# A change to a kernel

A Trainium2 kernel in Tile. Each change is traced through the code before it is run; then its result is given, and at the end why.

## The inputs

From the reference program:

~~~python
D_MODEL = 1024
BATCH = 1
SEQ = 512
DEPTH = 2
GRID_W = 64
CTX_LEN = 256
EPS = 1e-6
F_MIN = 1e-6
A_HEAD_DIM = 128
A_HEADS = D_MODEL // (2 * A_HEAD_DIM)
A_WIDTH = A_HEADS * A_HEAD_DIM
HGRN_CHUNK = 64
B_GROUPS = 4
B_WIDTH = D_MODEL - A_WIDTH
B_GROUP_DIM = B_WIDTH // B_GROUPS
B_CHUNK = 128
EV_IN = 5 * A_WIDTH + 2 * B_WIDTH
C_WIDTH = D_MODEL // 4
C_GROUPS = 4
C_GROUP_DIM = C_WIDTH // C_GROUPS
MLA_V_DIM = 128
MLA_HEADS = (D_MODEL - C_WIDTH) // MLA_V_DIM
MLA_NOPE = 128
MLA_ROPE = 64
MLA_QK = MLA_NOPE + MLA_ROPE
Q_LORA = 384
KV_LORA = 256
OD_IN = C_WIDTH + Q_LORA + KV_LORA + MLA_ROPE
ROPE_THETA = 10000.0
ATTN_BLOCK = 128
D_FF = 2816
CONV_W = 3
kernel_name = 'hybrid_flow_backbone'
~~~

The reference program's inputs, by name, type and shape:

~~~text
x: float32 [1, 512, 1024]
c: float32 [1, 1024]
ctx: float32 [1, 256, 1024]
c_ctx: float32 [1024]
ada_w: float32 [2, 1024, 6144]
ada_b: float32 [2, 6144]
norm_mix_w: float32 [2, 1024]
norm_ffn_w: float32 [2, 1024]
ev_w_in: float32 [1, 1024, 3584]
ev_lb_logits: float32 [1, 2, 512]
ev_onorm_w: float32 [1, 128]
ev_vnorm_w: float32 [1, 4, 128]
ev_ws: float32 [1, 4, 128, 128]
ev_bs: float32 [1, 4, 128]
ev_w_out: float32 [1, 1024, 1024]
od_w_in: float32 [1, 1024, 960]
od_qa_norm_w: float32 [1, 384]
od_w_qb: float32 [1, 384, 1152]
od_kva_norm_w: float32 [1, 256]
od_w_kvb: float32 [1, 256, 1536]
od_q_norm_w: float32 [1, 192]
od_k_norm_w: float32 [1, 192]
od_w_out: float32 [1, 1024, 1024]
ffn_w_up: float32 [2, 1024, 5632]
ffn_conv_w: float32 [2, 3, 2816]
ffn_conv_b: float32 [2, 2816]
ffn_w_down: float32 [2, 2816, 1024]
~~~

## The kernel

This version passes the check below. Parts that the changes do not touch are left out, as marked.

~~~python
import math
from collections import deque
from contextlib import ExitStack
import numpy as np
import concourse.bass as bass
import concourse.tile as tile
from concourse import mybir
from concourse._compat import with_exitstack
F32 = mybir.dt.float32
F32R = mybir.dt.float32r
I32 = mybir.dt.int32
U8 = mybir.dt.uint8
AF = mybir.ActivationFunctionType
ALU = mybir.AluOpType
AX = mybir.AxisListType
PSUM = bass.MemoryType.PSUM
P = 128
D = 1024
KD = D // P
NL = 512
NCX = 256
NT = NL + NCX
EPS = 1e-6
F_MIN = 1e-6
D_FF = 2816
NFF = D_FF // P
NH_A = 4
NH = 6
NFQ = 258
SEGS = ((NCX, NL), (0, NCX))
FF_GROUPS = ((3, 3, 3, 3, 3, 3, 4), (2, 4, 4, 4, 4, 4))
FF_PLAIN = (2, 3)
PROD_ON_V = ((2,), (0, 1, 2, 3))
PROD_OWN = ((6,), (0, 4, 5, 6))
PROD_UNITS = ((0,), (1, 2, 3), (4,), (5,), (6,))
PROD_USE = (0, 1, 2, 3, 4, 5, 6)
PROD_FIRST = (0, 1, 2, 3, 4, 5, 6)
def _ff_per(layer, g):
    return 8 // FF_GROUPS[layer][g]
def prod_order(layer, t):
    return PROD_FIRST if t == FF_PLAIN[layer] else PROD_USE
# ... lines 42 to 88 left out
def _ffn_chunks(layer):
    o = []
    groups, starts, seq = _ff_order(layer)
    for kind, i, *cs in seq:
        if kind == "up":
            o.append((f"up{layer}", i))
            o.append((f"up{layer}", NFF + i))
        else:
            for r in range(2 if i == len(groups) - 1 and layer == 0 else 1):
                o += [(f"down{layer}_{i}", c) for c in cs[0]]
    return o
def _ktile(w, c0, n):
    k = w.shape[0] // P
    return w[:, c0:c0 + n].reshape(k, P, n).transpose(1, 0, 2).reshape(P, k * n)
# ... lines 103 to 153 left out
CHUNK_F = {"ev_in": 1024, "ev_v": 1024, "ev_vp": 1024, "ev_out": 1024, "od_out": 1024, "up0": 1024,
# ... lines 155 to 159 left out
VEC = {}
# ... lines 161 to 166 left out
NVEC = _n
def cols(a):
    a = np.asarray(a).reshape(-1, P)
    return a.T
# ... lines 171 to 187 left out
NMSK = 5 * 32 + P
# ... lines 189 to 204 left out
NCST = P + 1
# ... lines 206 to 236 left out
def chunk_offsets():
    off = {}
    n = 0
    for key in chunk_order():
        if key not in off:
            off[key] = n
            n += P * CHUNK_F[key[0]]
    return off
class _Stream:
    def __init__(self, nc, w, raw_pool, hl_pool, order, offs, split, last_pool, sums):
# ... lines 247 to 252 left out
        while i < len(order):
            kind, t = order[i]
            if kind[:2] == "up" and FF_PLAIN[int(kind[2:])] <= t < NFF:
                for u in PROD_UNITS:
                    self.units.append((i, u))
# ... lines 258 to 265 left out
    def raw_own(self, key):
        return key[0] == "up1" and key[1] >= NFF + FF_PLAIN[1]
    def load(self, n):
        while self.n_dma < len(self.order):
# ... lines 270 to 277 left out
            else:
                t = self.raw_pool.tile([P, f], F32, tag="raw", name="raw")
# ... lines 280 to 283 left out
    def prep(self):
# ... lines 285 to 287 left out
        if u is None:
# ... lines 289 to 291 left out
            h = self.hl_pool.tile([P, f], F32R, tag="w", name="wh")
            l = self.hl_pool.tile([P, f], F32R, tag="w", name="wl")
# ... lines 294 to 297 left out
        else:
# ... lines 299 to 302 left out
            for j in u:
# ... lines 304 to 308 left out
                else:
                    w_ = self.hl_pool.tile([P, 1024], F32R, tag="w", name="wp")
# ... lines 311 to 318 left out
    def products(self, layer, u, g, v, ts):
        V, S, G = self.nc.vector, self.nc.scalar, self.nc.gpsimd
# ... lines 321 to 336 left out
    def ready(self):
        if self.n_unit == len(self.units):
            return False
        i, u = self.units[self.n_unit]
        used = sum(self.live.values())
        if u is None:
            return used <= 4 if any(len(k) == 3 for k in self.live) else len(self.live) < 2
        own = PROD_OWN[int(self.order[i][0][2:])]
        return used + len([j for j in u if j not in own]) <= 6 and not self.own & set(u)
    def next(self, key):
        assert self.items[self.pos] == key, (self.items[self.pos], key)
        if self.pos:
            k = self.items[self.pos - 1]
            self.live.pop(k)
            self.own -= set(k[2:])
        while key not in self.hl:
            self.prep()
        while self.ready():
            self.prep()
        self.pos += 1
        self.load(2 if self.part is None else 3)
        return self.hl.pop(key)
@with_exitstack
def backbone(ctx: ExitStack, tc, w, xt, ada, vec, cst, msk, rop, wst, bs, pew, out):
    nc = tc.nc
    V, S, G, T = nc.vector, nc.scalar, nc.gpsimd, nc.tensor
    cp = ctx.enter_context(tc.tile_pool(name="const", bufs=1))
    sm = ctx.enter_context(tc.tile_pool(name="small", bufs=4))
    wraw = ctx.enter_context(tc.tile_pool(name="wraw", bufs=3))
    whl = ctx.enter_context(tc.tile_pool(name="whl", bufs=6))
    tp = ctx.enter_context(tc.tile_pool(name="tmp", bufs=3))
    pp = ctx.enter_context(tc.tile_pool(name="psum", bufs=1, space=PSUM))
    def bank(tag):
        tag = "mm" if tag == "mm" else "aux"
        return pp.tile([P, 512], F32, tag=tag, name=tag, bufs=4)
    vt = cp.tile([P, NVEC], F32, name="vt")
    ct = cp.tile([P, NCST], F32, name="ct")
# ... lines 374 to 377 left out
    def vcol(name, j=0, n=1):
        o, wd = VEC[name]
        return vt[:, o + j:o + j + n]
    mods = [cp.tile([P, 48, 2], F32, name=f"mods{l}") for l in range(2)]
    xlp = ctx.enter_context(tc.tile_pool(name="xlp", bufs=1))
    lb = cp.tile([P, 8], F32, name="lb")
    omlb = cp.tile([P, 8], F32, name="omlb")
    sc_pad = cp.tile([P, KD, 32], F32, name="sc_pad")
    def rsqrt(v, y, n):
        with tc.high_priority(200):
            t = sm.tile([P, n], F32, tag=f"rst{n}", name="rst", bufs=1 if n > 64 else 2)
            yi, vi = y.bitcast(I32), v.bitcast(I32)
            V.tensor_scalar(yi, vi, 1, None, op0=ALU.logical_shift_right)
            V.tensor_scalar(yi, yi, -1, 0x5F3759DF, op0=ALU.mult, op1=ALU.add)
            for _ in range(3):
                V.tensor_tensor(t[:], v, y, op=ALU.mult)
                V.scalar_tensor_tensor(t[:], t[:], -0.5, y, op0=ALU.mult, op1=ALU.mult)
                V.scalar_tensor_tensor(y, t[:], 1.5, y, op0=ALU.add, op1=ALU.mult)
# ... lines 396 to 407 left out
    def split(kind, raw, h, l):
        S.copy(h, raw)
        e = G if kind in on_pool else V
        e.tensor_tensor(l, raw, h.bitcast(F32), op=ALU.subtract)
    on_pool = {"dft_c", "ev_v", "qb_a", "qb_b", "kvb_k", "kvb_v", "od_out", "ev_out", "dft_t", "down0_3", "od_f", "od_q", "od_kv", "ev_in", "ev_vp", "up0", "up1"}
    on_pool |= {f"down{l}_{g}" for l in range(2) for g in range(len(FF_GROUPS[l]) - 1)} | {"down1_3"}
    ws = _Stream(nc, w, wraw, whl, chunk_order(), chunk_offsets(), split, lambda l, dt=F32R: last_pool[l](dt),
                 lambda l, n: sum_pool[l](n))
    def mm3(ps, a, b, first, last):
        T.matmul(ps, a[0], b[0], start=first, stop=False)
        T.matmul(ps, a[0], b[1], start=False, stop=False)
        T.matmul(ps, a[1], b[0], start=False, stop=last)
    bg = {"gla": deque(), "ada": deque(), "sum": deque()}
    def advance(kind):
        q = bg[kind]
        while q:
            try:
                next(q[0])
                return True
            except StopIteration:
                q.popleft()
        return False
    def drain(kind):
        while advance(kind):
            pass
    n_tick = [0]
    def tick():
        n_tick[0] += 1
        advance("gla")
        if n_tick[0] % 2:
            advance("ada")
    l0 = ExitStack()
    ap_ = l0.enter_context(tc.tile_pool(name="adap", bufs=3))
    sp = l0.enter_context(tc.tile_pool(name="slots", bufs=10))
    lx = ExitStack()
    xcp = lx.enter_context(tc.tile_pool(name="xcp", bufs=1, side="right"))
    spx = lx.enter_context(tc.tile_pool(name="slotsx", bufs=8, side="right"))
    l0c = l0.enter_context(tc.tile_pool(name="l0c", bufs=1))
    mk = l0c.tile([P, NMSK], U8, name="mk")
    wstt = l0c.tile([P, 512], F32, tag="sum0", name="wstt")
    bsb = l0c.tile([P, 512], F32, tag="sum1", name="bsb")
    ada_raw = {}
    ada_seq = [(l, g, k, hf if l or g else 1 - hf) for l in range(2) for g in range(3) for k in range(KD)
               for hf in range(2)]
    ada_n = [0]
    def ada_load(upto):
        while ada_n[0] < min(upto, len(ada_seq)):
            i = ada_n[0]
            if i < 8:
                t = spx.tile([P, 1024], F32, tag="X", name="ada_t")
            elif i < 13:
                t = sp.tile([P, 1024], F32, tag="S", name="ada_t")
            else:
                t = ada_late(i) if i >= 64 else ap_.tile([P, 1024], F32, tag="ada", name="ada_t")
            nc.sync.dma_start(t[:], ada[ada_seq[i]])
            ada_raw[i] = t
            ada_n[0] += 1
    def ada_group(l, g, rest):
        base = (l * 3 + g) * 16
        ps = bank("ad")
        for k in range(KD):
            for hf in range(2):
                i = base + 2 * k + hf
                ada_load(i + 1)
                t = ada_raw.pop(i)
                for j in range(2):
                    q = 2 * hf + j
                    T.matmul(ps[32 * q:32 * q + 32, :], sc_pad[:, k, :], t[:, j * 512:(j + 1) * 512],
                             start=(k == 0), stop=(k == KD - 1))
            ada_load(min(base + 2 * k + 5, 64 if base < 64 else 96))
            for _ in range(rest):
                yield
        asb = tp.tile([P, 512], F32, tag="t2k", name="asb")
        S.copy(asb[:], ps[:])
        pt = bank("ad")
        for b in range(4):
            T.transpose(pt[:, b * P:(b + 1) * P], asb[:, b * P:(b + 1) * P], ident)
        o = mods[l][:, g * 16:(g + 1) * 16, :].rearrange("p (j b) c -> p b j c", b=4)
        i0 = pt[:].rearrange("p (b j r) -> p b j r", b=4, r=32)[:, :, :, 0:2]
        i1 = vcol("ada_b", l * 48 + g * 16, 16).rearrange("p (j b) -> p b j", b=4).unsqueeze(3)
        for b in range(4):
            V.tensor_tensor(o[:, b], i0[:, b], i1[:, b].to_broadcast([P, 4, 2]), op=ALU.add)
        yield
    class Norm:
        def __init__(self, x, n):
            self.x, self.n = x, n
            self.acc = tp.tile([P, n], F32, tag=f"acc{n}", name="acc", bufs=1)
        def add(self, k):
            x = self.x(k)
            if k == 0:
                S.activation(self.acc[:], x, AF.Square)
                return
            t = tp.tile([P, self.n], F32, tag="t2k", name="sq")
            S.activation(t[:], x, AF.Square)
            V.tensor_tensor(self.acc[:], self.acc[:], t[:], op=ALU.add)
        def stats(self, *more):
            ps = bank("sc")
            rows = []
            for m in (self,) + more:
                m.row = len(rows)
                rows += [m.acc[:, r * P:(r + 1) * P] for r in range(m.n // P)]
            n = len(rows)
            for r, a in enumerate(rows):
                T.matmul(ps[:, r:r + 1], a, ones, start=True, stop=True)
            v = tp.tile([P, n], F32, tag="nv", name="nv", bufs=1)
            self.y = tp.tile([P, n], F32, tag=f"ny{self.n}", name="ny", bufs=1)
            V.tensor_scalar(v[:], ps[:, 0:n], 1.0 / D, EPS, op0=ALU.mult, op1=ALU.add)
            rsqrt(v[:], self.y[:], n)
            for m in more:
                m.y = self.y
        def spread(self):
            self.r = bank("sc")
            for r in range(self.n // P):
                T.matmul(self.r[:, r * P:(r + 1) * P], self.y[:, self.row + r:self.row + r + 1].to_broadcast([P, P]),
                         ident,
                         start=True, stop=True)
        def modulate(self, k, w1, sh, dst):
            n = self.n
            t = tp.tile([P, n], F32, tag="t2k", name="mt")
            V.scalar_tensor_tensor(t[:], self.x(k), w1, self.r[:, 0:n], op0=ALU.mult, op1=ALU.mult)
            S.activation(dst[0], t[:], AF.Identity, bias=sh)
            V.scalar_tensor_tensor(dst[1], t[:], sh, dst[0].bitcast(F32), op0=ALU.add, op1=ALU.subtract)
    def scale_vec(name, l, which, dst):
        sc = mods[l][:, which * 8:which * 8 + 8, :]
        nw = vcol(name, l * 8, 8).unsqueeze(2).to_broadcast([P, 8, 2])
        V.scalar_tensor_tensor(dst, sc, 1.0, nw, op0=ALU.add, op1=ALU.mult)
    def xseg(s):
        return (lambda k: xl[:, k, :]) if s == 0 else (lambda k: xc[:, k, :])
    def load_x():
        xl = xlp.tile([P, KD, NL], F32, tag="xl", name="xl")
        xc = xcp.tile([P, KD, NCX], F32, tag="xc", name="xc")
        for h in range(2):
            k = slice(4 * h, 4 * h + 4)
            nc.sync.dma_start(xl[:, k, :], xt[k, :, NCX:NT].rearrange("k p t -> p k t"))
        nc.sync.dma_start(xc[:], xt[:, :, 0:NCX].rearrange("k p t -> p k t"))
        return xl, xc
    x0 = [sp.tile([P, 2, NT], F32, tag="S", name="x0") for _ in range(KD // 2)]
    for k in range(KD):
        (nc.sync if k % 2 == 0 else nc.scalar).dma_start(x0[k // 2][:, k % 2, :], xt[k])
    ada_load(2)
    ws.load(1)
    ada_load(6)
    ws.load(3)
    ada_load(16)
    def x0seg(s):
        a, n = SEGS[s]
        return lambda k: x0[k // 2][:, k % 2, a:a + n]
    warm = bank("sc")
    for _ in range(36):
        T.matmul(warm[:, 0:P], ident, ident, start=True, stop=True)
    norms = [Norm(x0seg(s), SEGS[s][1]) for s in range(2)]
    for k in range(KD):
        for s in (1, 0):
            norms[s].add(k)
    w1 = cp.tile([P, 4, 8, 2], F32, name="w1")
    def xslot(dt=F32R):
        return sp.tile([P, 2, NT], dt, tag="S", name="slot")
    def xtile():
        return spx.tile([P, 2, NT], F32R, tag="X", name="xt")
    def sl(t, s):
        a, n = SEGS[s]
        return (t[:, 0, a:a + n], t[:, 1, a:a + n])
    quart = sm.tile([P, 2], F32, tag="quart", name="quart", bufs=1)
    V.tensor_tensor(quart[:], ident[:, 0:2], ident[:, 32:34], op=ALU.add)
    for q in (2, 3):
        V.tensor_tensor(quart[:], quart[:], ident[:, 32 * q:32 * q + 2], op=ALU.add)
    def first_mods(j):
        ps = bank("ad")
        for hf in (1, 0):
            t = ada_raw.pop(2 * j + 1 - hf)
            for k in range(KD):
                q = 32 * (k % 4)
                T.matmul(ps[q:q + 32, hf * P:(hf + 1) * P], sc_pad[:, k, :], t[:, k * P:(k + 1) * P],
                         start=k < 4, stop=k >= 4)
        a = tp.tile([P, 2, P], F32, tag="t2k", name="fm")
        S.copy(a[:].rearrange("p a b -> p (a b)"), ps[:, 0:2 * P])
        yield
        for hf in (1, 0):
            o = ps[:, 2 * P + 2 * hf:2 * P + 2 * hf + 2]
            T.matmul(o, a[:, hf, :], quart[:], start=True, stop=True)
            V.tensor_scalar(mods[0][:, 8 * hf + j, :], o, vcol("ada_b", 8 * hf + j), None, op0=ALU.add)
        V.scalar_tensor_tensor(w1[:, 0, j, :], mods[0][:, 8 + j, :], 1.0, vcol("nmix", j).to_broadcast([P, 2]),
                               op0=ALU.add, op1=ALU.mult)
        yield
    def first_x(j):
        x = xtile()
        for s in (1, 0):
            norms[s].modulate(j, w1[:, 0, j, s:s + 1], mods[0][:, j, s:s + 1], sl(x, s))
        X.append(x)
    AH = 2
    X = []
    pv = [bank("mm") for _ in range(4)] + [bank("sc") for _ in range(2)]
    rall = sp.tile([P, NT], F32, tag="S", name="rall")
    with tc.manual_schedule(engines={mybir.EngineType.PE}):
        norms[0].stats(norms[1])
        ahead = [first_mods(j) for j in range(KD)]
        next(ahead[0])
        next(ahead[0])
        for s in (1, 0):
            a, n = SEGS[s]
            norms[s].spread()
            V.tensor_copy(rall[:, a:a + n], norms[s].r[:, 0:n])
            norms[s].r = rall[:, a:a + n]
        first_x(0)
        next(ahead[1])
        next(ahead[1])
        for kk in range(4):
            wh, wl = ws.next(("ev_v", kk))
            for j in range(2):
                k = 2 * kk + j
                if k + 1 < KD:
                    first_x(k + 1)
                for c in range(6):
                    if c in (2, 4) and k + AH < KD:
                        next(ahead[k + AH])
                    a = (X[k][:, 0, c * P:(c + 1) * P], X[k][:, 1, c * P:(c + 1) * P])
                    mm3(pv[c][:], a, (wh[:, j * 512:(j + 1) * 512], wl[:, j * 512:(j + 1) * 512]),
                        k == 0, k == KD - 1)
    vv = [sp.tile([P, 3, 512], F32, tag="S", name="vv") for _ in range(2)]
    for l, g in ((0, 1), (0, 2), (1, 0)):
        bg["ada"].append(ada_group(l, g, 3))
    for c in range(6):
        S.copy(vv[c // 3][:, c % 3, :], pv[c][:])
    mk0 = sp.tile([P, NMSK], F32, tag="S", name="mk0")
    nc.scalar.dma_start(mk0[:], msk)
    G.tensor_copy(mk[:], mk0[:])
    nc.scalar.dma_start(wstt[:], wst)
    nc.scalar.dma_start(bsb[:], bs.to_broadcast([P, 512]))
    vtile = lambda c, h: vv[c // 3][:, c % 3, h * P:(h + 1) * P]
    def proj(key, src):
        wh, wl = ws.next(key)
        ps = (bank("mm"), bank("mm"))
        for k in range(KD):
            a = (wh[:, k * P:(k + 1) * P], wl[:, k * P:(k + 1) * P])
            for s in range(2):
                mm3(ps[s][:, 0:SEGS[s][1]], a, sl(src[k], s), k == 0, k == KD - 1)
            tick()
        return ps
    def gla(h, QG, FF, Y):
        q, sg = QG[:, 0, :], QG[:, 1, :]
        QQ, KK, SC = qk[:, 0:2, :], qk[:, 2:4, :], scr[:]
        def pick(a, off, dims):
            return bass.AP(a.tensor, a.offset + off, [list(a.ap[0])] + dims)
        V.tensor_scalar(KK, FF[:], -1.0, 1.0, op0=ALU.mult, op1=ALU.add)
        G.tensor_tensor(SC[:, 1, :], KK[:, 0, :], KK[:, 1, :], op=ALU.add)
        V.tensor_tensor(QQ[:, 0, :], q, FF[:, 1, :], op=ALU.mult)
        V.tensor_tensor(QQ[:, 1, :], q, FF[:, 0, :], op=ALU.mult)
        yield
        yield
        near = tp.tile([P, 6, 32], F32, tag="nv", name="near", bufs=1)
        def blocks(rhs):
            ps = bank("sc")
            for c in range(6):
                for u in range(4):
                    a = c * P + 32 * u
                    T.matmul(ps[32 * u:32 * u + 32, c * 32:c * 32 + 32], SC[:, 1, a:a + 32], rhs(a),
                             start=True, stop=True)
            return ps[:, 0:192].rearrange("p (c t) -> p c t", c=6)
        S.copy(near[:], blocks(lambda a: q[:, a:a + 32]))
        def merge_k(m):
            S.copy(SC[:, 1, :].rearrange("p (b h m) -> p b h m", h=2, m=m),
                   pick(KK, 0, [[2 * m, NT // (2 * m)], [NT + m, 2], [1, m]]))
        merge_k(1)
        yield
        yield
        for lv in range(7):
            m = 1 << lv
            nb = NT // (2 * m)
            dd = [[2 * m, nb], [NT + m, 2], [1, m]]
            if lv < 5:
                dims = [[2 * m, 16 // m], [NT + m, 2], [1, m]]
                ps = blocks(lambda a: pick(QQ, a, dims))
                V.copy_predicated(near[:], mk[:, 32 * lv:32 * lv + 32].unsqueeze(1).to_broadcast([P, 6, 32]), ps)
            else:
                dims = [[2 * m, P // (2 * m)], [NT + m, 2], [1, m]]
                for s, (a0, n) in enumerate(SEGS):
                    ps = bank("sc")
                    nj = n // P
                    for j in range(nj):
                        T.matmul(ps[:, j * P:(j + 1) * P], SC[:, 1, a0 + j * P:a0 + (j + 1) * P],
                                 pick(QQ, a0 + j * P, dims), start=True, stop=True)
                    if lv == 5:
                        S.copy(SC[:, 0, a0:a0 + n], ps[:, 0:n])
                    else:
                        V.copy_predicated(SC[:, 0, a0:a0 + n].rearrange("p (c t) -> p c t", c=nj),
                                          mk[:, 160:160 + P].unsqueeze(1).to_broadcast([P, nj, P]),
                                          ps[:, 0:n].rearrange("p (c t) -> p c t", c=nj))
                if lv == 5:
                    for u in range(4):
                        r = slice(32 * u, 32 * u + 32)
                        S.copy(SC[r, 0, :].rearrange("p (c t) -> p c t", c=6)[:, :, r], near[r])
            qa = pick(QQ, 0, dd)
            V.tensor_tensor(qa, qa, pick(FF[:], NT + m, [[2 * m, nb], [-(NT + m), 2], [0, m]]), op=ALU.mult)
            ka = pick(KK, 0, dd)
            V.tensor_tensor(ka, ka, pick(FF[:], m, [[2 * m, nb], [NT - m, 2], [0, m]]), op=ALU.mult)
            ta = pick(FF[:], 0, [[NT, 2], [2 * m, nb]])
            V.tensor_tensor(ta, ta, pick(FF[:], m, [[NT, 2], [2 * m, nb]]), op=ALU.mult)
            if lv < 6:
                merge_k(2 * m)
            yield
            yield
        tot = sm.tile([P, 2, 6], F32, tag="tot", name="tot")
        V.tensor_copy(tot[:], pick(FF[:], 0, [[NT, 2], [P, 6]]))
        seqs = ((0, 1, 2, 3, 4, 5), (1, 0, 5, 4, 3, 2))
        items = [(d, i, seqs[d][i]) for d in range(2) for i in range(5)]
        KT = FF[:].rearrange("p a b -> p (a b)")
        for g0 in range(0, 10, 4):
            grp = items[g0:g0 + 4]
            ps = bank("st")
            for j, (d, i, c) in enumerate(grp):
                T.transpose(ps[:, j * P:(j + 1) * P], KK[:, d, c * P:(c + 1) * P], ident)
            S.copy(KT[:, g0 * P:(g0 + len(grp)) * P], ps[:, 0:len(grp) * P])
            yield
        st = KK.rearrange("p a b -> p (a b)")
        for g0 in range(0, 10, 4):
            grp = items[g0:g0 + 4]
            ps = bank("st")
            for j, (d, i, c) in enumerate(grp):
                T.matmul(ps[:, j * P:(j + 1) * P], KT[:, (g0 + j) * P:(g0 + j + 1) * P], vtile(c, h),
                         start=True, stop=True)
            for j, (d, i, c) in enumerate(grp):
                e = g0 + j
                if i == 0:
                    V.tensor_copy(st[:, e * P:(e + 1) * P], ps[:, j * P:(j + 1) * P])
                else:
                    V.scalar_tensor_tensor(st[:, e * P:(e + 1) * P], st[:, (e - 1) * P:e * P], tot[:, d, c:c + 1],
                                           ps[:, j * P:(j + 1) * P], op0=ALU.mult, op1=ALU.add)
            yield
        ss = sm.tile([P, 6], F32, tag="ss", name="ss")
        rr = sm.tile([P, 6], F32, tag="rr", name="rr")
        po = []
        for s, (a0, n) in enumerate(SEGS):
            ps = bank("sc")
            for j in range(n // P):
                c = a0 // P + j
                o = ps[:, j * P:(j + 1) * P]
                more = [(d, seqs[d].index(c)) for d in range(2) if seqs[d].index(c) > 0]
                T.matmul(o, SC[:, 0, c * P:(c + 1) * P], vtile(c, h), start=True, stop=not more)
                for x, (d, i) in enumerate(more):
                    e = d * 5 + i - 1
                    T.matmul(o, QQ[:, 1 - d, c * P:(c + 1) * P], st[:, e * P:(e + 1) * P],
                             start=False, stop=x == len(more) - 1)
            for j in range(n // P):
                c = a0 // P + j
                junk = tp.tile([P, P], F32, tag="t2k", name="junk")
                S.activation(junk[:], ps[:, j * P:(j + 1) * P], AF.Square, accum_out=ss[:, c:c + 1])
            po.append(ps)
            yield
        V.tensor_scalar(ss[:], ss[:], 1.0 / P, EPS, op0=ALU.mult, op1=ALU.add)
        rsqrt(ss[:], rr[:], 6)
        for s, (a0, n) in enumerate(SEGS):
            nj = n // P
            V.tensor_tensor(SC[:, 1, a0:a0 + n].rearrange("p (c t) -> p c t", c=nj),
                            po[s][:, 0:n].rearrange("p (c t) -> p c t", c=nj),
                            rr[:, a0 // P:a0 // P + nj].unsqueeze(2).to_broadcast([P, nj, P]), op=ALU.mult)
        yield
        Y[h] = xslot()
        for s, (a0, n) in enumerate(SEGS):
            ps = bank("sc")
            for j in range(n // P):
                c = a0 + j * P
                T.transpose(ps[:, j * P:(j + 1) * P], SC[:, 1, c:c + P], ident)
            V.scalar_tensor_tensor(q[:, a0:a0 + n], ps[:, 0:n], vcol("onorm"), sg[:, a0:a0 + n],
                                   op0=ALU.mult, op1=ALU.mult)
            yh, yl = sl(Y[h], s)
            S.copy(yh, q[:, a0:a0 + n])
            G.tensor_tensor(yl, q[:, a0:a0 + n], yh.bitcast(F32), op=ALU.subtract)
        yield
    Y = [None] * KD
    qk = xlp.tile([P, 4, NT], F32, tag="xl", name="qk")
    scr = xcp.tile([P, 2, NT], F32, tag="xc", name="scr")
    for h in range(NH_A):
        QG = xslot(F32)
        FF = xslot(F32)
        for part in (0, 2, 3, 4):
            ps = proj(("ev_in", part * 4 + h), X)
            for s, (a0, n) in enumerate(SEGS):
                p_ = ps[s][:, 0:n]
                if part in (0, 4):
                    d = QG[:, 0 if part == 0 else 1, a0:a0 + n]
                    S.activation(d, p_, AF.Sigmoid)
                    V.tensor_tensor(d, p_, d, op=ALU.mult)
                else:
                    dr = part - 2
                    d = FF[:, dr, a0:a0 + n]
                    S.activation(d, p_, AF.Sigmoid)
                    j = dr * 4 + h
                    V.tensor_scalar(d, d, omlb[:, j:j + 1], lb[:, j:j + 1], op0=ALU.mult, op1=ALU.add)
                    V.tensor_scalar(d, d, F_MIN, None, op0=ALU.max)
        drain("gla")
        bg["gla"].append(gla(h, QG, FF, Y))
    vp = [sp.tile([P, 3, 512], F32, tag="S", name="vp") for _ in range(2)]
    ms = sm.tile([P, 24], F32, tag="ms", name="ms")
    mr = sm.tile([P, 24], F32, tag="mr", name="mr")
    for r in range(2):
        pv = [bank("mm") for _ in range(3)]
        for kk in range(4):
            wh, wl = ws.next(("ev_vp", kk))
            for c in range(3):
                for j in range(2):
                    k = 2 * kk + j
                    t0 = (3 * r + c) * P
                    a = (X[k][:, 0, t0:t0 + P], X[k][:, 1, t0:t0 + P])
                    mm3(pv[c][:], a, (wh[:, j * 512:(j + 1) * 512], wl[:, j * 512:(j + 1) * 512]),
                        k == 0, k == KD - 1)
                tick()
        for c in range(3):
            S.activation(vp[r][:, c, :], pv[c][:], AF.Gelu_apprx_tanh)
            t = tp.tile([P, 512], F32, tag="t2k", name="vsq")
            S.activation(t[:], vp[r][:, c, :], AF.Square)
            e = (3 * r + c) * 4
            V.tensor_reduce(ms[:, e:e + 4], t[:].rearrange("p (g d) -> p g d", g=4), axis=AX.X, op=ALU.add)
    V.tensor_scalar(ms[:], ms[:], 1.0 / P, EPS, op0=ALU.mult, op1=ALU.add)
    rsqrt(ms[:], mr[:], 24)
# ... lines 822 to 825 left out
    for g in range(4):
        ps = proj(("ev_in", 20 + g), X)
        U = xcp.tile([P, 2, NT], F32, tag="xc", name="U")
# ... lines 829 to 849 left out
    def residual(xs, ps, gate):
        V.scalar_tensor_tensor(xs, ps, gate, xs, op0=ALU.mult, op1=ALU.add)
    def residual(xs, ps, gate):
        V.scalar_tensor_tensor(xs, ps, gate, xs, op0=ALU.mult, op1=ALU.add)
    def out_pass(key, nk, src, dst, gcol, each, chunks=None):
        per = 8 // nk
        for m in range(KD):
            if chunks is not None and m // per not in chunks:
                continue
            if m % per == 0:
                wh, wl = ws.next((key, m // per))
            d = dst(m)
            ps = [bank("mm") for _ in d]
# ... lines 863 to 872 left out
    def mod_hook(nrm, w1c, shc, dst, extra):
        def each(m):
            if m == 0:
                nrm.stats()
            extra(m)
            if m == 2:
                nrm.spread()
            if m >= 2:
                for k in range(8 * (m - 2) // 6, 8 * (m - 1) // 6):
                    nrm.modulate(k, w1c(k), shc(k), dst(k))
        return each
    def ffn(layer, X, src, parts, late, down_last):
# ... lines 885 to 889 left out
        def up(t, first):
            ch = [ws.next((f"up{layer}", t))]
            if first:
                ch.append(ws.next((f"up{layer}", NFF + t)))
            ps = [[bank("mm") for _ in range(nbanks)] for _ in range(1)]
            def mms(i, s, k0=0, k1=KD):
                c0, b, bc, n = parts[s]
                wh, wl = ch[i]
                for k in range(k0, k1):
                    mm3(ps[i][b][:, bc:bc + n], (wh[:, k * P:(k + 1) * P], wl[:, k * P:(k + 1) * P]), src(X[k], s),
                        k == 0, k == KD - 1)
# ... lines 901 to 913 left out
            else:
                for i in range(2):
                    if i:
                        ch.append(ws.next((f"up{layer}", NFF + t)))
                        ps.append([bank("mm") for _ in range(nbanks)])
                    for k in range(KD):
# ... lines 920 to 930 left out
        def whole(x):
            return (x[:, 0, 0:nw], x[:, 1, 0:nw])
# ... lines 933 to 935 left out
        def tv(i, kk):
            if layer and i < 2:
                return X[4 * i + kk][:, :, nw:nw + nh]
            t = tt[(0 if layer else 2 * i) + kk // 2][:].rearrange("p a b -> p (a b)")[:, 0:4 * nh]
            return t.rearrange("p (k s n) -> p k s n", k=2, s=2)[:, kk % 2]
# ... lines 941 to 958 left out
        def replace(t4):
            for kk in range(4):
                x = X[kk]
                S.copy(x[:, 0, n2], t4[:, kk, :])
                G.tensor_tensor(x[:, 1, n2], t4[:, kk, :], x[:, 0, n2].bitcast(F32), op=ALU.subtract)
        def xq(k0, n):
            return [(X[k0 + kk][:, 0, n], X[k0 + kk][:, 1, n]) for kk in range(4)]
        def up_products(t, gate):
            ts = [[(tv(i, kk)[:, 0, :], tv(i, kk)[:, 1, :]) for kk in range(4)] for i in range(3)]
            rhs = [xq(0, n1), ts[1], xq(4, n2), ts[0], ts[2], xq(4, n1), xq(0, n2)]
            def product(j, ps):
                h, l = ws.next((f"up{layer}", t, j))
                for kk in range(4):
                    mm3(ps[:, 0:nh], (h[:, kk * P:(kk + 1) * P], l[:, kk * P:(kk + 1) * P]), rhs[j][kk],
                        kk == 0, kk == 3)
                return ps[:, 0:nh]
            def add(o, a, b):
                V.tensor_tensor(o, a, b, op=ALU.add)
            b1, b2, b4, b3 = bank("mm"), bank("mm"), bank("aux"), bank("aux")
            u = tp.tile([P, nh], F32, tag="t2k", name="u")
            w_ = tp.tile([P, nh], F32, tag="t2k", name="w")
# ... lines 980 to 993 left out
        for kind, i, *cs in seq:
            if kind == "up" and i >= plain:
                gate = t1tile()
                u, w_ = up_products(i, gate)
# ... lines 998 to 1055 left out
        def late():
            nr[1].spread()
            for k in range(KD):
                nr[1].modulate(k, w1[:, w1i, k, 1:2], mods[shl][:, shi + k, 1:2], sl(Xn[k], 1))
        return Xn, (nr[1].stats, late)
    X, late = two_pass("ev_out", KD, Y4, 0, 16, 1, "nffn", 4, 0, 24, xtile, False)
    t1tile = lambda: ap_.tile([P, NT], F32, tag="ada", name="t1")
    ttile = xslot
    def sums0(n):
        if n == 1:
            return [tp.tile([P, 512], F32, tag="t2k", name="sum")[:]]
        return [l0c.tile([P, 512], F32, tag=f"sum{i}", name="sum")[:] for i in range(2)] + \
            [tp.tile([P, 512], F32, tag="acc512", name="sum", bufs=1)[:]]
    sum_pool[0] = sums0
    last_pool[0] = lambda dt: ap_.tile([P, 1024], dt, tag="ada", name="wp")
# ... lines 1071 to 1073 left out
    def down_last0(key, n, pairs):
        drain("ada")
        res["X"], res["late"] = two_pass(key, n, pairs, 0, 40, 2, "nmix", 1, 1, 0, xtile, True)
# ... lines 1077 to 1079 left out
    lp = ctx.enter_context(tc.tile_pool(name="l1", bufs=17))
    l1p = ctx.enter_context(tc.tile_pool(name="l1p", bufs=4))
    def lt(dt=F32R):
        return lp.tile([P, 2, NL], dt, tag="L", name="lt")
    def hl_out(h, l, ps):
        S.copy(h, ps)
        V.tensor_tensor(l, ps, h.bitcast(F32), op=ALU.subtract)
    def hl_scaled(h, l, ps, wcol):
        S.activation(h, ps, AF.Copy, scale=wcol)
        V.scalar_tensor_tensor(l, ps, wcol, h.bitcast(F32), op0=ALU.mult, op1=ALU.subtract)
    def sumsq(ps, acc):
        junk = tp.tile([P, 384], F32, tag="t2k", name="junk")
        S.activation(junk[:, 0:ps.shape[-1]], ps, AF.Square, accum_out=acc)
    def rstd(ssq, n, scale):
        r = sm.tile([P, n], F32, tag="rsd", name="rsd")
        if isinstance(scale, float):
            V.tensor_scalar(ssq, ssq, scale, EPS, op0=ALU.mult, op1=ALU.add)
        rsqrt(ssq, r[:], n)
        return r
    def rope(dst, src, heads):
# ... lines 1100 to 1102 left out
        tmp = tp.tile([P, 2, n, 2, 16], F32, tag="t2k", name="rope")
# ... lines 1104 to 1112 left out
    def tok_proj(name, n, tiles, banks, between):
        for kk in range(4):
            if kk in between:
                between[kk]()
            wh, wl = ws.next((name, kk))
            for c, b in zip(tiles, banks):
                for j in range(2):
                    k = 2 * kk + j
                    a = (X[k][:, 0, c * P:(c + 1) * P], X[k][:, 1, c * P:(c + 1) * P])
                    mm3(b[:, 0:n], a, (wh[:, j * n:(j + 1) * n], wl[:, j * n:(j + 1) * n]), k == 0, k == KD - 1)
    pf = [bank("mm") for _ in range(4)]
    tok_proj("od_f", 256, range(2, 6), pf, {2: late[0]})
    XF = [lt() for _ in range(2)]
# ... lines 1126 to 1131 left out
    ks = sm.tile([P, 12], F32, tag="ks", name="ks")
# ... lines 1133 to 1144 left out
    def kv_pair(k, lat):
        if lat:
            return kvl[k][:, 0, :], kvl[k][:, 1, :]
        t = kvl[2][:, k, :]
        return t[:, 0:NCX], t[:, NCX:2 * NCX]
    def turn_kv(k):
        for s, (a0, n) in enumerate(SEGS):
            ps = bank("sc")
            for j in range(n // P):
                c = a0 // P + j
                t = kvr[c][:, k * P:(k + 1) * P] if k < 2 else kp2[:, c].rearrange("p g d -> p (g d)")
                T.transpose(ps[:, j * P:(j + 1) * P], t, ident)
            if k < 2:
                h, l = kv_pair(k, s == 0)
                hl_scaled(h, l, ps[:, 0:n], vcol("kva", k))
            else:
                hl_out(kpe[:, 0, a0:a0 + n], kpe[:, 1, a0:a0 + n], ps[:, 0:n])
# ... lines 1162 to 1164 left out
    kp = ctx.enter_context(tc.tile_pool(name="l1k", bufs=9, side="right"))
    l1c = ctx.enter_context(tc.tile_pool(name="l1c", bufs=1, side="right"))
    pewb = l1c.tile([P, 128], F32, name="pewb")
    nc.scalar.dma_start(pewb[:], pew.to_broadcast([P, 128]))
    rope_t = l1c.tile([P, 512], F32, name="rope_t")
    nc.scalar.dma_start(rope_t[:], rop)
    rope6 = rope_t[:].rearrange("p (s j g a i) -> p s j g a i", s=2, j=4, g=2, a=2)
    def kt(dt=F32R):
        return kp.tile([P, 2, NT], dt, tag="K", name="kt")
    qs = sm.tile([P, 4], F32, tag="qs", name="qs")
    qtmp = []
    for j in range(4):
        t = l1p.tile([P, NT], F32, tag="P", name="qt")
# ... lines 1178 to 1184 left out
    def turn_q(k):
        ps = bank("st")
        for j in range(4):
            T.transpose(ps[:, j * P:(j + 1) * P], qtmp[j][:, k * P:(k + 1) * P], ident)
        hl_scaled(ql[k][:, 0, :], ql[k][:, 1, :], ps[:], vcol("qa", k))
    kpe = kt()
    kp0 = tp.tile([P, 6, 64], F32, tag="t2k", name="kp0")
# ... lines 1192 to 1198 left out
    A = []
    Y = []
    def fourier_tokens():
        pd = [bank("mm") for _ in range(4)]
        for kk in range(4):
            wh, wl = ws.next(("dft_t", kk))
            for i in range(4):
                c, s = divmod(i, 2)
# ... lines 1207 to 1213 left out
    def fourier_channels():
        wh, wl = ws.next(("dft_c", 0))
        for c in range(2):
            y = lt()
# ... lines 1218 to 1222 left out
            e = tp.tile([P, NFQ], F32, tag="t2k", name="even")
            t = tp.tile([P, NL], F32, tag="t2k", name="yf")
# ... lines 1225 to 1233 left out
    s28 = [sm.tile([P, 28], F32, tag="s28", name="s28", bufs=2) for _ in range(2)]
    r28 = [sm.tile([P, 28], F32, tag="r28", name="r28", bufs=2) for _ in range(2)]
    def queries(p, out):
# ... lines 1237 to 1239 left out
        s16 = s28[p % 2][:, 0:16].rearrange("p (a b) -> p a b", b=4)
        ca, cb = ws.next(("qb_a", p)), ws.next(("qb_b", p))
        for j in range(4):
            ps = bank("mm")
# ... lines 1244 to 1256 left out
    def stats(p, c0, c1):
        with tc.high_priority(200):
            v = s28[p % 2]
            if c0 == 0:
                v4 = v[:, 0:16].rearrange("p (a b) -> p a b", b=4)
                V.tensor_scalar(v4[:, :, 0:2], v4[:, :, 0:2], 1.0 / 128, EPS, op0=ALU.mult, op1=ALU.add)
                V.tensor_scalar(v4[:, :, 2:4], v4[:, :, 2:4], 1.0 / 64, EPS, op0=ALU.mult, op1=ALU.add)
            if c1 == 28:
                V.tensor_scalar(v[:, 16:28], v[:, 16:28], 1.0 / 128, EPS, op0=ALU.mult, op1=ALU.add)
            rsqrt(v[:, c0:c1], r28[p % 2][:, c0:c1], c1 - c0)
    def scale_queries(p, rq, rp, s16):
        r = r28[p % 2][:, 0:16].rearrange("p (a b) -> p a b", b=4)
        pe = rp[:, 0, :].rearrange("p (j g d) -> p j g d", j=4, g=2)
        p8 = rp[:, 0, :].rearrange("p (n d) -> p n d", n=8)
        V.tensor_tensor(pe, pe, r[:, :, 2:4].unsqueeze(3).to_broadcast([P, 4, 2, 64]), op=ALU.mult)
        V.tensor_tensor(p8, p8, pewb[:, 0:64].unsqueeze(1).to_broadcast([P, 8, 64]), op=ALU.mult)
        rope(rp[:, 1, :].rearrange("p (n d) -> p n d", n=8), p8, 2)
        q4 = rq.rearrange("p j (g d) -> p j g d", g=2)
        G.tensor_tensor(q4, q4, r[:, :, 0:2].unsqueeze(3).to_broadcast([P, 4, 2, P]), op=ALU.mult)
# ... lines 1276 to 1295 left out
    def keys(p, out):
        raw = [lt(F32) for _ in range(2)]
        rk = [raw[c // 2][:, c % 2, :] for c in range(3)]
        s12 = s28[p % 2][:, 16:28]
        ck = ws.next(("kvb_k", p))
        for x in range(3):
            ps = bank("mm")
# ... lines 1303 to 1314 left out
    def scale_keys(p, rk, s12):
        r = r28[p % 2][:, 16:28]
        for x in range(3):
            t = rk[x].rearrange("p (g d) -> p g d", g=4)
            (G if x == 1 else V).tensor_tensor(t, t, r[:, 4 * x:4 * x + 4].unsqueeze(2).to_broadcast([P, 4, P]), op=ALU.mult)
# ... lines 1320 to 1346 left out
    def project_v(p):
        vt_ = [kt() for _ in range(2)]
        v4 = [vt_[c // 3][:].rearrange("p a (b c) -> p (a b) c", c=256)[:, 2 * (c % 3):2 * (c % 3) + 2, :]
              for c in range(6)]
        cv = ws.next(("kvb_v", p))
        for c0 in range(0, 6, 2):
            ps = bank("mm")
# ... lines 1354 to 1365 left out
    def run(gen):
        for _ in gen:
            pass
    def ada_late(i):
        if i >= 80:
            return lp.tile([P, 1024], F32, tag="L", name="ada_t")
        return kt(F32)[:].rearrange("p a b -> p (a b)")[:, 0:1024]
    def fill(n):
        for _ in range(n):
            advance("ada")
# ... lines 1376 to 1400 left out
    def steps(n):
        for _ in range(n):
            advance("pj")
    def scores(p, i, j, bc):
# ... lines 1405 to 1413 left out
        m = sm.tile([P, 8], F32, tag="mx", name="mx")
# ... lines 1415 to 1418 left out
        e = l1p.tile([P, NT], F32, tag="P", name="pr")
# ... lines 1420 to 1425 left out
    def turn(es, g):
        ps = bank("sc")
        for x in range(2):
            for u in range(2):
                T.transpose(ps[:, (2 * x + u) * P:(2 * x + u + 1) * P], es[u][:, (2 * g + x) * P:(2 * g + x + 1) * P],
                            ident)
        t = kt()[:, :, 0:NL]
        hl_out(t[:, 0, :], t[:, 1, :], ps[:])
        return t
    def pv(unit, t, g, po):
        p, i, hf = unit
        v4 = pairs[p][2]
        for x in range(2):
            v = v4[2 * g + x]
            c = slice(x * 256, (x + 1) * 256)
            mm3(po[:, 0:256], (v[:, 0, i * P:(i + 1) * P], v[:, 1, i * P:(i + 1) * P]), (t[:, 0, c], t[:, 1, c]),
                2 * g + x == 0, 2 * g + x == 5)
# ... lines 1443 to 1447 left out
    def finish_unit(unit, t, po):
        pv(unit, t, 2, po)
        p, i, hf = unit
        if hf == 0:
            yh[2 * p + i] = lt()
        y = yh[2 * p + i]
        c = slice(hf * 256, (hf + 1) * 256)
        hl_out(y[:, 0, c], y[:, 1, c], po[:, 0:256])
        if hf == 1:
            Y.append(y)
    for un in units + [None]:
# ... lines 1459 to 1463 left out
        if pend is not None:
            finish_unit(*pend)
            pend = None
        if un is not None and un[1:] == (0, 0):
            if un[0]:
                project_v(un[0])
# ... lines 1470 to 1477 left out
        if prev is not None:
# ... lines 1479 to 1486 left out
            pend = (prev[0], t2, po)
        if un is not None and un[1:] == (1, 1):
            drain("pj")
        for _ in range(4):
# ... lines 1491 to 1499 left out
    X = [kt() for _ in range(KD)]
    def src(x, s):
        return (x[:, 0, half[s]], x[:, 1, half[s]])
# ... lines 1503 to 1506 left out
    def late1():
        nr[1].spread()
        for k in range(KD):
            nr[1].modulate(k, w1c(k), shc(k), src(X[k], 1))
    t1tile = lambda: l1p.tile([P, NT], F32, tag="P", name="t1")
    acttile = ttile = lt
    def sums1(n):
        if n == 1:
            return [tp.tile([P, 512], F32, tag="t2k", name="sum")[:]]
        t = kt(F32)[:].rearrange("p a b -> p (a b)")
        return [t[:, i * 512:(i + 1) * 512] for i in range(3)]
    sum_pool[1] = sums1
    last_pool[1] = lambda dt: lp.tile([P, 1024], dt, tag="L", name="wp")
    xdst = lambda m: [xl[:, m, :]]
    def down_last1(key, n, prs):
        out_pass(key, n, prs, xdst, lambda m, s: mods[1][:, 40 + m, 0:1],
                 lambda m: nc.sync.dma_start(out[m * P:(m + 1) * P, :], xl[:, m, :]))
    ffn(1, X, src, [(0, 0, 0, 256), (256, 0, 256, 256)], (nr[1].stats, late1), down_last1)
_NAMES = ("w", "xt", "ada", "vec", "cst", "msk", "rop", "wst", "bs", "pew")
def kernel(**inputs):
# ... lines 1527 to 1531 left out
    for name in _NAMES:
        a = np.ascontiguousarray(laid[name])
        arrays[f"in_{name}_dram"] = a
        args.append(nc.dram_tensor(f"in_{name}_dram", a.shape, mybir.dt.from_np(a.dtype), kind="ExternalInput").ap())
    args.append(nc.dram_tensor("out_0_dram", (D, NL), F32, kind="ExternalOutput").ap())
# ... lines 1537 to 1541 left out
~~~

## The check

Each version is built for the chip and then run in the instruction-level simulator with its race detector on. The run must end, and the outputs must be finite and agree with the reference within bounds. A version can fail by a data race, a semaphore race, a deadlock, NaN or inf, wrong values, a read of memory that it has not written, or a refusal by the build. The simulator fills memory that was never written with NaN and refuses most reads of bytes that still belong to an earlier tile. Tile gives a tile its slot at its first write; tiles of one tag take their slots in the order in which the code first writes them, while other ready work may be reordered; a deadlock over slots is found when the kernel is built.

## Change 1, to the kernel above

~~~diff
--- before.py
+++ after.py
@@ -610,7 +610,6 @@
             norms[s].r = rall[:, a:a + n]
         first_x(0)
         next(ahead[1])
-        next(ahead[1])
         for kk in range(4):
             wh, wl = ws.next(("ev_v", kk))
             for j in range(2):
@@ -618,6 +617,8 @@
                 if k + 1 < KD:
                     first_x(k + 1)
                 for c in range(6):
+                    if c == 1 and k == 0:
+                        next(ahead[1])
                     if c in (2, 4) and k + AH < KD:
                         next(ahead[k + AH])
                     a = (X[k][:, 0, c * P:(c + 1) * P], X[k][:, 1, c * P:(c + 1) * P])
~~~

### Trace

1. The diff has two hunks.
 - Hunk A removes the second `next(ahead[1])` before `for kk in range(4)`. It touches the second half of `first_mods(1)`: two small matmuls into its aux bank, the writes of `mods[0][:, 1, :]` and `mods[0][:, 9, :]`, and the write of `w1[:, 0, 1, :]`.
 - Hunk B adds `if c == 1 and k == 0: next(ahead[1])` inside the c loop, ahead of the `mm3` for c=1. It touches the same buffers: aux bank, tag `t2k`, `mods[0]`, `w1`.

2. What each `next` emits. `first_mods(j)` has two yields. The first `next` runs `ps = bank("ad")`, sixteen matmuls over `ada_raw`, and `S.copy(a[:]..., ps[:, 0:2 * P])`. The second runs `T.matmul(o, a[:, hf, :], quart[:], ...)`, then `V.tensor_scalar(mods[0][:, 8 * hf + j, :], o, ...)` for hf=1 and 0, then `V.scalar_tensor_tensor(w1[:, 0, j, :], mods[0][:, 8 + j, :], ...)`. For j=1 the columns are `mods[0][:, 9]`, `mods[0][:, 1]` and `w1[:, 0, 1]`. The number of `next` calls on `ahead[1]` stays at two, so no StopIteration arises.

3. Slots: does holding `fm` of j=1 longer jam tag `t2k` (bufs=3)? After the first `next(ahead[1])`, `first_x(1)` takes two `mt` tiles, so fm1 plus two make three. The next is fm2 at k=0, c=2. It reuses fm1's slot, released by the two quart matmuls placed at c=1, earlier in the PE order. Those matmuls need only `a` and `quart`. No cycle here.

4. Banks: tag aux has 4 buffers. At that point the code holds the ad bank of j=1. The spread banks are released by the `V.tensor_copy(rall...)` copies, since `norms[s].r` then points at `rall`. `pv[4]` and `pv[5]` are first written at c=4 and c=5 of k=0, and `bank("ad")` of j=2 at c=2. One ad bank for j=1, one for j=2 and the two pv banks fit in 4, and j=1's is done at c=1. This closes.

5. PE order under `manual_schedule` for k=0: c=0 `mm3` on X[0], then the two quart matmuls, then c=1 `mm3`. X[0] comes from `first_x(0)`, which uses `w1[:, 0, 0, ...]` and `mods[0][:, 0, ...]`, written by the two calls on `ahead[0]`. That part is sound.

6. Who first reads column 1? In the trip kk=0, j=0, k=0 the lines run in this order: `if k + 1 < KD: first_x(k + 1)`, and only afterwards `for c in range(6)`. So `first_x(1)` is traced before the c loop reaches c=1. It calls `norms[s].modulate(1, w1[:, 0, 1, s:s + 1], mods[0][:, 1, s:s + 1], sl(x, s))` for s=1, then s=0.

7. Inside `modulate`: `V.scalar_tensor_tensor(t[:], self.x(k), w1, self.r[:, 0:n], ...)` reads `w1[:, 0, 1, 1:2]`, and `S.activation(dst[0], t[:], AF.Identity, bias=sh)` reads `mods[0][:, 1, 1:2]`. Has anything written those bytes before? `w1` is a fresh tile of pool `const`. Its only earlier write is `w1[:, 0, 0, :]`, from `ahead[0]`. `mods[0]` has only columns 0 and 8 written. The background `ada_group` calls are queued later and start from group (0,1). So the answer is no.

8. Could the scheduler put the write first anyway? Dependencies follow the traced order: the read is traced first, so the later write of `w1[:, 0, 1, :]` becomes a write after a read and must wait for the read. Every schedule therefore reads unwritten bytes. It is not a race, because the two accesses are ordered, only the wrong way round.

9. Middle and last trips: at k=1, `first_x(2)` needs column 2. `ahead[2]` is stepped at c=2 and c=4 of k=0, both before it. For k=5, `ahead[7]` is stepped, ahead of `first_x(7)` at k=6. Only column 1 is affected.

10. Consequence downstream: the unwritten scalars hold the simulator's NaN fill, so X[1] high and low would be NaN, and the k=1 `mm3` would carry that into all six pv banks. The left-out `prep` and `load` do not bear on this.

11. Weighing: slots, banks and PE order close without a jam. The one fault is certain on every schedule, and it is met at the Vector instruction of `first_x(1)`: a read of `w1[:, 0, 1, 1:2]` before any write. NaN on the way is the consequence of that read, so the forecast is a read of never-written memory, with NaN as the next likeliest label.

Verdict before the run: it reads memory that it has not written, or goes out of bounds (chance of passing: 2 in 100).

### Result

The version read memory that it had not written, or went out of bounds.

~~~text
RuntimeError: Attempt to read data for sbuf tensor w1_245 (id: 55) accessed memory that's uninitialized
~~~

## Trying a fix

Steps 6 to 8 found this: `w1_245` in the message is the tile `w1`, whose column 1 `first_x(1)` reads unwritten. The repair must trace `first_x(1)` after the moved `next(ahead[1])`; moving the reader keeps the change's place for the call. Step 9 clears the other columns.

~~~diff
--- before.py
+++ after.py
@@ -615,9 +615,10 @@
             for j in range(2):
                 k = 2 * kk + j
-                if k + 1 < KD:
+                if 0 < k < KD - 1:
                     first_x(k + 1)
                 for c in range(6):
                     if c == 1 and k == 0:
                         next(ahead[1])
+                        first_x(1)
                     if c in (2, 4) and k + AH < KD:
                         next(ahead[k + AH])
~~~

`w1` and `mods[0]` get column 1 just before `first_x(1)` reads it, and `X[1]` is appended before k=1 uses it. The order of first writes in `t2k` stays: `fm` of j=1, two `mt` tiles, then `fm` of j=2 at c=2. The two small matmuls between c=0 and c=1 wait only for an earlier copy and `quart`. `X` still gains eight tiles in order, so a slot or bank jam is unlikely. Chance of passing: 94 in 100.

The patched version passed the check.

The run confirms that column 1 is written before its readers; the patched version was not run on a chip. This cures the fault and keeps the changed place. Stepping `ahead[1]` before `first_x(1)`, ahead of the c loop, would also work but lose that place. "wait only for an earlier copy and `quart`" is false: the hf=0 matmul also waits for the hf=1 `V.tensor_scalar` reading the same bank.

## Why change 1 failed

A generator step that writes a column must be traced before that column's reader; the order of the code's lines and the refused read give this rule. Before the change, the second `next(ahead[1])` ahead of the `for kk` loop protected these lines. On a chip (not run) the same order would scale `X[1]` by leftover SBUF bytes and spoil all six `pv` sums.

The trace in hindsight. The forecast before the first run was right. Step 6 decided it, completed by steps 7 and 8. Recounted, these hold: two yields, sixteen plus two matmuls, and `ahead[7]` stepped at k=5 before its use at k=6.

Step 3's "It reuses fm1's slot" is a guess, since any free `t2k` slot would serve. Its "Those matmuls need only `a` and `quart`" leaves out a wait: Tile keeps two engines apart on one bank of a tile, so the hf=0 matmul follows the hf=1 `V.tensor_scalar`. That write waits for nothing later in the PE order, so no cycle arises. Step 10's NaN in the six banks was never reached, because the read itself is refused.

A deadlock over slots is found when the kernel is built, and the failing version got as far as a refused read in the simulator. The conclusion of steps 3 and 4 that nothing jams therefore holds for it, and the patched version passed too. Neither run shows the exact counts.

To carry over. When a generator's `next` call is moved, list what that step writes and find the first traced reader of those columns, including calls placed just ahead of the loop that now holds the step.
